# A change to a kernel

A Trainium2 kernel in Tile. Each change is traced through the code before it is run; then its result is given, and at the end why.

## The inputs

From the reference program:

~~~python
D_MODEL = 1024
BATCH = 1
SEQ = 2048
DEPTH = 1
D_MIX = D_MODEL
D_REC = D_MIX // 2
D_ATT = D_MIX - D_REC
N_LRU_BLOCKS = 8
LRU_BLOCK = D_REC // N_LRU_BLOCKS
LRU_C = 8.0
CONV_WIDTH = 4
HEAD_DIM = 64
N_HEADS = D_ATT // HEAD_DIM
DILATED_PATTERNS = ((128, 1), (512, 4), (2048, 16))
ROPE_THETA = 10000.0
NORM_EPS = 1e-6
NEG_INF = -1e30
D_IN_PROJ = 2 * D_REC + 4 * D_ATT
SPLIT_IDX = (D_REC, 2 * D_REC, 2 * D_REC + D_ATT, 2 * D_REC + 2 * D_ATT, 2 * D_REC + 3 * D_ATT)
kernel_name = 'hymba_rglru_dilated_attn_layer'
_drawn_inputs = setup_inputs
def setup_inputs(seed: int = 0) -> dict:
    key = jax.random.key(seed)
    ks = jax.random.split(key, 20)
    D = D_MODEL
    nrm = lambda k, shape, fan_in: jax.random.normal(k, shape, jnp.float32) * fan_in ** -0.5
    x = jax.random.normal(ks[0], (BATCH, SEQ, D), jnp.float32)
    c = jax.random.normal(ks[1], (BATCH, D), jnp.float32)
    offsets = jax.random.randint(ks[2], (BATCH, 1), 0, 4096, dtype=jnp.int32)
    positions = offsets + jnp.arange(SEQ, dtype=jnp.int32)[None, :]
    w_ada = nrm(ks[3], (DEPTH, D, 3 * D), D) * 0.5
    b_ada = 0.02 * jax.random.normal(ks[4], (DEPTH, 3 * D), jnp.float32)
    norm_pre = 1.0 + 0.1 * jax.random.normal(ks[5], (DEPTH, D), jnp.float32)
    norm_post = 1.0 + 0.1 * jax.random.normal(ks[6], (DEPTH, D), jnp.float32)
    w_in = nrm(ks[7], (DEPTH, D, D_IN_PROJ), D)
    conv_w = nrm(ks[8], (DEPTH, CONV_WIDTH, D_REC), CONV_WIDTH)
    conv_b = 0.02 * jax.random.normal(ks[9], (DEPTH, D_REC), jnp.float32)
    w_rg_a = nrm(ks[10], (DEPTH, N_LRU_BLOCKS, LRU_BLOCK, LRU_BLOCK), LRU_BLOCK)
    b_rg_a = 0.02 * jax.random.normal(ks[11], (DEPTH, D_REC), jnp.float32)
    w_rg_x = nrm(ks[12], (DEPTH, N_LRU_BLOCKS, LRU_BLOCK, LRU_BLOCK), LRU_BLOCK)
    b_rg_x = 0.02 * jax.random.normal(ks[13], (DEPTH, D_REC), jnp.float32)
    a_c = jax.random.uniform(ks[14], (DEPTH, D_REC), jnp.float32, 0.9, 0.999)
    a_base = a_c ** (1.0 / LRU_C)
    lru_lambda = jnp.log(a_base) - jnp.log1p(-a_base)
    norm_rec = 1.0 + 0.1 * jax.random.normal(ks[15], (DEPTH, D_REC), jnp.float32)
    norm_att = 1.0 + 0.1 * jax.random.normal(ks[16], (DEPTH, D_ATT), jnp.float32)
    w_out = nrm(ks[17], (DEPTH, D_MIX, D), D_MIX)
    return {'x': x, 'c': c, 'positions': positions, 'w_ada': w_ada, 'b_ada': b_ada,
            'norm_pre': norm_pre, 'norm_post': norm_post, 'w_in': w_in, 'conv_w': conv_w,
            'conv_b': conv_b, 'w_rg_a': w_rg_a, 'b_rg_a': b_rg_a, 'w_rg_x': w_rg_x,
            'b_rg_x': b_rg_x, 'lru_lambda': lru_lambda, 'norm_rec': norm_rec,
            'norm_att': norm_att, 'w_out': w_out}
def setup_inputs(seed=0):
    import zlib
    import numpy as np
    out = dict(_drawn_inputs(seed))
    spreads = {}
    factors = {'conv_b': 4.177,
     'b_rg_a': 52.13,
     'b_rg_x': 24.328,
     'norm_rec': 10.729,
     'norm_att': 4.854,
     'w_rg_a': 2.7}
    for name, (base, spread) in spreads.items():
        noise = np.random.default_rng([zlib.crc32(name.encode()), seed]).standard_normal(out[name].shape)
        drawn = base * np.exp(spread * noise) if base else spread * noise
        out[name] = __import__('jax').numpy.asarray(drawn.astype(out[name].dtype))
    for name, factor in factors.items():
        out[name] = (out[name] * factor).astype(out[name].dtype)
    return out
~~~

## The kernel

This version passes the check below. Parts that the changes do not touch are left out, as marked.

~~~python
import math
from contextlib import ExitStack
import concourse.bass as bass
import concourse.tile as tile
from concourse import mybir
F32 = mybir.dt.float32
F32R = mybir.dt.float32r
I32 = mybir.dt.int32
AF = mybir.ActivationFunctionType
ALU = mybir.AluOpType
AX = mybir.AxisListType
PSUM = bass.MemoryType.PSUM
DRAM = bass.MemoryType.DRAM
P = 128
T = 2048
D = 1024
KC = D // P
DR = 512
E_IN = 3072
NH = 8
CH = 512
# ... lines 22 to 24 left out
OXA, OGA, OQ, OK_, OV, OGB = 0, 512, 1024, 1536, 2048, 2560
VW = 65
# ... lines 27 to 29 left out
TWO_PI_2 = round((2.0 * math.pi - TWO_PI_1) / _q) * _q
TWO_PI_3 = 2.0 * math.pi - TWO_PI_1 - TWO_PI_2
INV_TWO_PI = 1.0 / (2.0 * math.pi)
MAGIC = 12582912.0
class Layer:
    def __init__(self, tc, io):
# ... lines 36 to 41 stand in the diff
        nc.sync.dma_start(self.ident, io["ident"])
        rows = ld.tile([80, P], F32, name="rows")
        r = 0
        spans = {}
        for name, n in (("c", 8), ("b_ada", 24), ("norm_pre", 8), ("conv_w", 16), ("conv_b", 4),
                        ("b_rg_a", 4), ("b_rg_x", 4), ("lru_lambda", 4), ("norm_rec", 4), ("norm_att", 4)):
            src = io[name]
            src = src.rearrange("a (k p) -> (a k) p", p=P) if len(src.shape) == 2 else \
# ... lines 50 to 52 left out
            r += n
        cp = ps.tile([P, 512], F32, name="cp", tag="mm")
        nc.tensor.transpose(cp[:, 0:80], rows, self.ident[0:80, 0:80])
        self.cols = pool.tile([P, 80], F32, name="cols")
        nc.vector.tensor_copy(self.cols, cp[:, 0:80])
# ... lines 58 to 69 stand in the diff
        nc.vector.memset(self.tiny, 2.0 ** -114)
        self.halfpi = pool.tile([P, 1], F32, name="halfpi")
        nc.vector.memset(self.halfpi, math.pi / 2)
        self.silu_c = pool.tile([P, KC], F32, name="silu_c")
        nc.scalar.activation(self.silu_c, self.col["c"], AF.Sigmoid)
        nc.vector.tensor_mul(self.silu_c, self.silu_c, self.col["c"])
        self.G = pool.tile([P, KC], F32, name="G")
        self.S = pool.tile([P, KC], F32, name="S")
        self.GP = pool.tile([P, D], F32, name="GP")
        self.ss_rec = pool.tile([P, T // P], F32, name="ss_rec")
        self.negc8 = pool.tile([P, 4], F32, name="negc8")
        self.c8 = pool.tile([P, 4], F32, name="c8")
    def softplus(self, ld):
        nc = self.nc
        lam = self.col["lru_lambda"]
        v = nc.vector
        az = ld.tile([P, 4], F32, name="az")
        v.tensor_scalar(az, lam, -1.0, None, ALU.mult)
        v.tensor_tensor(az, az, lam, ALU.max)
        y = ld.tile([P, 4], F32, name="spy")
        nc.scalar.activation(y, az, AF.Exp, scale=-1.0)
        d = ld.tile([P, 4], F32, name="spd")
        v.tensor_scalar(d, y, 2.0, None, ALU.add)
        v.reciprocal(d, d)
        s = ld.tile([P, 4], F32, name="sps")
        v.tensor_mul(s, y, d)
        s2 = ld.tile([P, 4], F32, name="sps2")
        v.tensor_mul(s2, s, s)
        acc = ld.tile([P, 4], F32, name="spacc")
        v.tensor_scalar(acc, s2, 1.0 / 17.0, 1.0 / 15.0, ALU.mult, ALU.add)
        for n in (13, 11, 9, 7, 5, 3, 1):
            v.tensor_mul(acc, acc, s2)
            v.tensor_scalar(acc, acc, 1.0 / n, None, ALU.add)
        v.tensor_mul(acc, acc, s)
        v.tensor_scalar(acc, acc, 2.0, None, ALU.mult)
        z = ld.tile([P, 4], F32, name="spz")
        v.tensor_scalar(z, lam, -1.0, 0.0, ALU.mult, ALU.max)
        v.tensor_add(acc, acc, z)
        v.tensor_scalar(self.c8, acc, LRU_C, None, ALU.mult)
        v.tensor_scalar(self.negc8, acc, -LRU_C, None, ALU.mult)
    def gate_weights(self, pool, ld):
# ... lines 111 to 117 stand in the diff
                    st[64 * two:64 * two + 64, :, 64 * two:64 * two + 64],
                    io[nm].rearrange("a (j two) p q -> two p (a j) q", two=2)[two])
            hi = pool.tile([P, 4, P], F32R, name=nm + "_h")
            lo = pool.tile([P, 4, P], F32R, name=nm + "_l")
# ... lines 122 to 153 stand in the diff
        nc.vector.memset(ones, 1.0)
        nc.sync.dma_start(self.GP, self.io["norm_post"].to_broadcast([P, D]))
        for half in range(2):
            gp = ps.tile([P, 512], F32, name="gp", tag="mm")
            for k in range(4):
                dg = ld.tile([P, P], F32, name="dg")
                nc.vector.tensor_scalar(dg, self.ident, g[:, 4 * half + k:4 * half + k + 1], None, ALU.mult)
                nc.tensor.matmul(gp[:, k * P:(k + 1) * P], lhsT=ones, rhs=dg, start=True, stop=True)
            sl = slice(half * 512, half * 512 + 512)
            nc.vector.tensor_tensor(self.GP[:, sl], gp, self.GP[:, sl], ALU.mult)
# ... lines 164 to 183 stand in the diff
        v.tensor_mul(cos, s, s)
# ... lines 185 to 197 stand in the diff
            nc.sync.dma_start(x, self.io["x"][0][r0:r0 + P, :])
            for n in range(2):
                sq = xp.tile([P, CH], F32, name="sq", tag="sq", bufs=1)
                nc.scalar.activation(sq, x[:, n * CH:(n + 1) * CH], AF.Square, accum_out=ss2[:, t, n:n + 1])
            xs.append(x)
        nc.vector.tensor_reduce(ss, ss2, AX.X, ALU.add)
        nc.scalar.activation(ss, ss, AF.Sqrt, scale=1.0 / D, bias=self.eps)
# ... lines 205 to 210 stand in the diff
                nc.tensor.transpose(pt[:, t * P:(t + 1) * P], xs[t][:, k * P:(k + 1) * P], self.ident)
            g, s = self.G[:, k:k + 1], self.S[:, k:k + 1]
            nc.scalar.activation(hh[:, k, :], pt, AF.Identity, scale=g, bias=s)
            hf = xp.tile([P, CH], F32, name="hf", tag="hf", bufs=2)
# ... lines 215 to 228 stand in the diff
                oh, ol = wh[:, kk, :], wl[:, kk, :]
                if rotary:
# ... lines 231 to 240 stand in the diff
        (wh, wl), (hh, hl) = w, h
        o = ps.tile([P, CH], F32, name=name, tag="mm")
        sl = slice(s * P, (s + 1) * P)
        for k in range(KC):
            nc.tensor.matmul(o, lhsT=wh[:, k, sl], rhs=hh[:, k, :], start=k == 0, stop=False)
            nc.tensor.matmul(o, lhsT=wh[:, k, sl], rhs=hl[:, k, :], start=False, stop=False)
            nc.tensor.matmul(o, lhsT=wl[:, k, sl], rhs=hh[:, k, :], start=False, stop=k == KC - 1)
        return o
    def tmajor(self, ps, w, h, t, name):
        nc = self.nc
        (wh, wl), (hh, hl) = w, h
        o = ps.tile([P, CH], F32, name=name, tag="mm")
        sl = slice(t * P, (t + 1) * P)
        for k in range(KC):
            nc.tensor.matmul(o[:, 0:256], lhsT=hh[:, k, sl], rhs=wh[:, k, :], start=k == 0, stop=False)
# ... lines 256 to 380 stand in the diff
        for s in range(2):
            nc.sync.dma_start(kl[64 * s:64 * s + 64, :].bitcast(F32),
                              self.qk_s["k"][2 * pr + s, 1].rearrange("two c t -> (two c) t"))
        outs = [op.tile([P, 16, 2, 66], F32, name=f"o{p}") for p in range(3)]
        vts = []
        for s in range(2):
# ... lines 387 to 389 left out
            for half in range(2):
                rows = slice(64 * half, 64 * half + 64)
                nc.sync.dma_start(qs[rows, :].bitcast(F32), self.qk_s["q"][h, half ^ s].rearrange("two c t -> (two c) t"))
                nc.sync.dma_start(kh[rows, :].bitcast(F32), self.qk_s["k"][h, 0].rearrange("two c t -> (two c) t"))
            hi = slice(64 * s, 64 * s + 64)
            for p in range(3):
# ... lines 396 to 410 left out
                elif p == 1:
                    units = [(4 * n + r, slice(512 * n + r, 512 * n + 512, 4),
                              slice(512 * max(n - 1, 0) + r, 512 * n + 512, 4), 4 * max(n - 1, 0) + r, 4 * n + r)
                             for n in range(4) for r in range(4)]
                else:
                    units = [(r, slice(r, T, 16), slice(r, T, 16), r, r) for r in range(16)]
                for g in self.groups(units):
# ... lines 418 to 427 stand in the diff
                self.transposed(wk, ps, todo[i - lag1])
            if 0 <= i - lag2:
                ctx = todo[i - lag2]
                if "args" in ctx:
                    self.values(wk, ps, ctx)
                else:
                    self.store_pair(ctx["pair"], ctx["outs"])
    def store_pair(self, pr, outs):
        nc = self.nc
        for p in range(3):
            src = outs[p]
            dst = self.o_s[p][:, 2 * pr:2 * pr + 2, :]
# ... lines 440 to 459 left out
        g, qs, kh, kl, hi, vt, out, s = ctx["args"]
        sp = ps.tile([P, 512], F32, name="sp", tag="s")
        for (b, qsl, ksl, bp, bc), o, n in g:
# ... lines 463 to 491 left out
        g, qs, kh, kl, hi, vt, out, s = ctx["args"]
        pT = ctx["pT"]
        pv = ps.tile([P, 4, 66], F32, name="pvo", tag="pv")
        for k, ((b, qsl, ksl, bp, bc), o, n) in enumerate(g):
# ... lines 496 to 514 left out
        nc.scalar.activation(out, ss, AF.Sqrt, scale=1.0 / n, bias=self.eps)
        nc.vector.reciprocal(out, out)
    def final_tile(self, ld, wk, ps, b, out):
        nc = self.nc
        v = nc.vector
        r0 = b * P
        rows = slice(r0, r0 + P)
# ... lines 522 to 524 left out
        gb = ld.tile([P, DR], F32, name="gbt")
        nc.sync.dma_start(gb, self.gb_s[rows, :])
        ya = ld.tile([P, 2, 4, P], F32R, name="yat")
        for kind in range(2):
            nc.sync.dma_start(ya[:, kind].bitcast(F32), self.y_s[kind, :, rows].rearrange("(j p) t -> p j t", p=P))
        x = ld.tile([P, D], F32, name="xt")
        nc.sync.dma_start(x, self.io["x"][0][rows, :])
        ra = wk.tile([P, 1], F32, name="ra")
# ... lines 533 to 566 left out
        sq = wk.tile([P, D], F32, name="fsq")
        nc.scalar.activation(sq[:, 0:DR], y, AF.Square, accum_out=ssb)
        self.rsqrt_mean(ssb, ssb, DR)
        py = ps.tile([P, 512], F32, name="pyT", tag="tr")
        for j in range(4):
            nc.tensor.transpose(py[:, j * P:(j + 1) * P], y[:, j * P:(j + 1) * P], self.ident)
        yh = wk.tile([P, 4, P], F32R, name="ybh")
        yl = wk.tile([P, 4, P], F32R, name="ybl")
        nc.scalar.copy(yh.rearrange("p j t -> p (j t)"), py)
        v.tensor_tensor(yl.rearrange("p j t -> p (j t)"), py, yh.rearrange("p j t -> p (j t)").bitcast(F32), ALU.subtract)
        for n in range(2):
            pb = ps.tile([P, 512], F32, name="pmixb", tag="mm")
            sl = slice(n * 512, n * 512 + 512)
# ... lines 580 to 582 left out
                nc.tensor.matmul(pb, lhsT=yl[:, j], rhs=self.wo_h[:, 4 + j, sl], start=False, stop=j == 3)
            v.scalar_tensor_tensor(mixa[:, sl], pb, ssb, mixa[:, sl], ALU.mult, ALU.add)
        ssm = wk.tile([P, 1], F32, name="ssm")
        nc.scalar.activation(sq, mixa, AF.Square, accum_out=ssm)
        self.rsqrt_mean(ssm, ssm, D)
# ... lines 588 to 600 stand in the diff
            self.y_s = dr.tile([2, DR, T], F32R, name="y_s").bitcast(F32)
            self.o_s = [dr.tile([T, NH, 66], F32, name=f"o_s{p}") for p in range(3)]
            halo = const.tile([P, 4, 3], F32, name="halo")
# ... lines 604 to 664 stand in the diff
        self.last = pools[-1][0]
        self.i = 0
    def tile(self, shape, dt, name, tag):
        if tag == "mm":
            pool = self.turn[self.i % len(self.turn)]
            self.i += 1
            return pool.tile(shape, dt, name=name, tag=tag, bufs=sum(p is pool for p in self.turn))
        return self.last.tile(shape, dt, name=name, tag=tag, bufs=2)
_INS = ["x", "c", "positions", "w_ada", "b_ada", "norm_pre", "norm_post", "w_in", "conv_w", "conv_b",
        "w_rg_a", "b_rg_a", "w_rg_x", "b_rg_x", "lru_lambda", "norm_rec", "norm_att", "w_out"]
def _constants():
    import numpy as np
    ident = np.eye(P, dtype=np.float32)
# ... lines 678 to 684 stand in the diff
def kernel(**inputs):
    import numpy as np
    import concourse.bacc as bacc
    from concourse.bass_utils import run_bass_kernel_spmd
    nc = bacc.Bacc("TRN2", target_bir_lowering=False, num_devices=1)
    arrays, io = {}, {}
    named = {n: np.ascontiguousarray(inputs[n]) for n in _INS}
    named.update(_constants())
    for name, a in named.items():
        arrays[f"in_{name}"] = a
        io[name] = nc.dram_tensor(f"in_{name}", a.shape, mybir.dt.from_np(a.dtype), kind="ExternalInput").ap()
# ... lines 696 to 700 left out
~~~

## The check

Each version is built for the chip and then run in the instruction-level simulator with its race detector on. The run must end, and the outputs must be finite and agree with the reference within bounds. A version can fail by a data race, a semaphore race, a deadlock, NaN or inf, wrong values, a read of memory that it has not written, or a refusal by the build. The simulator fills memory that was never written with NaN and refuses most reads of bytes that still belong to an earlier tile. Tile gives a tile its slot at its first write; tiles of one tag take their slots in the order in which the code first writes them, while other ready work may be reordered; a deadlock over slots is found when the kernel is built. The race detector takes semaphore waits and drains, with what follows from them, as order. Queue order serves between TensorE's matmuls and transposes, except in the row-tile case below; on another engine it does not order a compute instruction's write after an earlier compute instruction's read, whatever the distance. It also counts as data races, when nothing orders them, two engines on one PSUM bank and 32-partition quadrant, reads included; two matmuls from different row tiles of one tiling mode into one bank and quadrant; and two Pool instructions in which different Q7 cores both read or both write the same 16 partitions, the cores being counted from each operand's start partition. A wait on an engine's compute instruction covers its earlier compute instructions. Most reads of SBUF or PSUM bytes last written under another tensor's name are refused, padding included.

## Change 1, to the kernel above

~~~diff
--- before.py
+++ after.py
@@ -36,6 +36,16 @@
         self.tc = tc
         self.nc = tc.nc
         self.io = io
+        self.now = 0
+        self.later = []
+    def defer(self, steps, fn):
+        self.later.append((self.now + steps, fn))
+    def tick(self, n=1):
+        self.now += n
+        due = [f for t, f in self.later if t <= self.now]
+        self.later = [(t, f) for t, f in self.later if t > self.now]
+        for f in due:
+            f()
     def constants(self, pool, ld, ps):
         nc, io = self.nc, self.io
         self.ident = pool.tile([P, P], F32, name="ident")
@@ -58,12 +68,10 @@
         self.col = {k: self.cols[:, a:a + n] for k, (a, n) in spans.items()}
         self.freq = pool.tile([P, 1], F32, name="freq")
         nc.sync.dma_start(self.freq, io["freq"])
-        self.mask = pool.tile([P, 512], F32, name="mask")
+        self.mask = pool.tile([P, 256], F32, name="mask")
         nc.sync.dma_start(self.mask, io["mask"])
-        self.onez = pool.tile([P, 8], F32, name="onez")
-        for h in range(4):
-            nc.vector.memset(self.onez[:, 2 * h:2 * h + 1], 1.0)
-            nc.vector.memset(self.onez[:, 2 * h + 1:2 * h + 2], 0.0)
+        self.ones = pool.tile([P, 1], F32, name="ones")
+        nc.vector.memset(self.ones, 1.0)
         self.eps = pool.tile([P, 1], F32, name="eps")
         nc.vector.memset(self.eps, EPS)
         self.tiny = pool.tile([P, 1], F32, name="tiny")
@@ -111,7 +119,7 @@
         nc, io = self.nc, self.io
         self.gw = {}
         for nm in ("w_rg_a", "w_rg_x"):
-            st = ld.tile([P, 4, P], F32, name=nm + "_st", tag="gst")
+            st = ld.tile([P, 4, P], F32, name=nm + "_st", tag="xc")
             nc.vector.memset(st, 0.0)
             for two in range(2):
                 nc.sync.dma_start(
@@ -122,32 +130,47 @@
             nc.vector.tensor_copy(hi, st)
             nc.vector.tensor_tensor(lo, st, hi.bitcast(F32), ALU.subtract)
             self.gw[nm] = (hi, lo)
-    def ada_cols(self, wada, ps, part, tag):
-        nc = self.nc
-        acc = ps.tile([P, 512], F32, name=f"ada{part}", tag=tag)
-        for e4 in range(4):
-            w = wada.tile([P, KC, 256], F32, name="wada", tag="wh" if e4 % 2 else "wl")
-            nc.sync.dma_start(
-                w, self.io["w_ada"][0][:, part * D + e4 * 256:part * D + (e4 + 1) * 256].rearrange(
+    def ada_scale_shift(self, hp, tags, ps, ld):
+        nc = self.nc
+        ba = self.col["b_ada"]
+        acc = [ps.tile([P, 512], F32, name=f"ada{n}", tag="mm") for n in range(2)]
+        sc = ld.tile([P, KC], F32, name="sc")
+        for e in range(2):
+            for part in (1, 0):
+                w = hp.tile([P, KC, 512], F32, name="wada", tag=tags[part])
+                col = part * D + e * 512
+                for k4 in range(2):
+                    nc.sync.dma_start(
+                        w[:, 4 * k4:4 * k4 + 4], self.io["w_ada"][0][k4 * 512:(k4 + 1) * 512, col:col + 512].rearrange(
+                            "(k p) e -> p k e", p=P))
+                for s in range(4):
+                    j = 4 * e + s
+                    for k in range(KC):
+                        nc.tensor.matmul(acc[part][:, j:j + 1], lhsT=w[:, k, s * P:(s + 1) * P],
+                                         rhs=self.silu_c[:, k:k + 1], start=k == 0, stop=k == KC - 1)
+                sl = slice(4 * e, 4 * e + 4)
+                if part:
+                    nc.vector.tensor_add(sc[:, sl], acc[1][:, sl], ba[:, KC + 4 * e:KC + 4 * e + 4])
+                    nc.vector.scalar_tensor_tensor(self.G[:, sl], sc[:, sl], 1.0, self.col["norm_pre"][:, sl],
+                                                   ALU.add, ALU.mult)
+                else:
+                    nc.vector.tensor_add(self.S[:, sl], acc[0][:, sl], ba[:, sl])
+    def ada_gate(self, wp, ps, ld):
+        nc = self.nc
+        a = ps.tile([P, 512], F32, name="ada2", tag="mm")
+        for e in range(4):
+            w = []
+            for k4 in range(2):
+                st = wp.tile([P, 4, 256], F32, name="wst", bufs=self.wst_bufs)
+                col = 2 * D + e * 256
+                nc.sync.dma_start(st, self.io["w_ada"][0][k4 * 512:(k4 + 1) * 512, col:col + 256].rearrange(
                     "(k p) e -> p k e", p=P))
+                w.append(st)
             for s in range(2):
-                j = 2 * e4 + s
+                j = 2 * e + s
                 for k in range(KC):
-                    nc.tensor.matmul(acc[:, j:j + 1], lhsT=w[:, k, s * P:(s + 1) * P],
+                    nc.tensor.matmul(a[:, j:j + 1], lhsT=w[k // 4][:, k % 4, s * P:(s + 1) * P],
                                      rhs=self.silu_c[:, k:k + 1], start=k == 0, stop=k == KC - 1)
-        return acc
-    def ada_scale_shift(self, wada, ps, ld):
-        nc = self.nc
-        ba = self.col["b_ada"]
-        a = self.ada_cols(wada, ps, 1, "mm")
-        sc = ld.tile([P, KC], F32, name="sc")
-        nc.vector.tensor_add(sc, a[:, 0:KC], ba[:, KC:2 * KC])
-        nc.vector.scalar_tensor_tensor(self.G, sc, 1.0, self.col["norm_pre"], ALU.add, ALU.mult)
-        b = self.ada_cols(wada, ps, 0, "mm")
-        nc.vector.tensor_add(self.S, b[:, 0:KC], ba[:, 0:KC])
-    def ada_gate(self, wada, ps, ld):
-        nc = self.nc
-        a = self.ada_cols(wada, ps, 2, "mm")
         g = ld.tile([P, KC], F32, name="gcol")
         nc.vector.tensor_add(g, a[:, 0:KC], self.col["b_ada"][:, 2 * KC:3 * KC])
         ones = ld.tile([P, P], F32, name="onesq")
@@ -164,20 +187,20 @@
     def trig(self, pool, wk, c):
         nc = self.nc
         v = nc.vector
-        pi = wk.tile([P, CH], I32, name="pos_i", tag="tr0")
+        pi = wk.tile([P, CH], I32, name="pos_i", tag="ac")
         nc.sync.dma_start(pi, self.io["positions"][:, c * CH:(c + 1) * CH].to_broadcast([P, CH]))
-        a = wk.tile([P, CH], F32, name="ang", tag="tr1")
+        a = wk.tile([P, CH], F32, name="ang", tag="bs")
         v.tensor_copy(a, pi)
         v.tensor_scalar(a, a, self.freq, None, ALU.mult)
-        n = wk.tile([P, CH], F32, name="turns", tag="tr2")
+        n = wk.tile([P, CH], F32, name="turns", tag="as_")
         v.tensor_scalar(n, a, INV_TWO_PI, MAGIC, ALU.mult, ALU.add)
         v.tensor_scalar(n, n, MAGIC, None, ALU.subtract)
         for part in (TWO_PI_1, TWO_PI_2, TWO_PI_3):
             v.scalar_tensor_tensor(a, n, -part, a, ALU.mult, ALU.add)
-        s = wk.tile([P, CH], F32, name="sin_h", tag="tr2")
+        s = wk.tile([P, CH], F32, name="sin_h", tag="as_")
         nc.scalar.activation(s, a, AF.Sin, scale=0.5)
         nc.scalar.activation(a, a, AF.Abs)
-        ch = wk.tile([P, CH], F32, name="cos_h", tag="tr3")
+        ch = wk.tile([P, CH], F32, name="cos_h", tag="bc")
         nc.scalar.activation(ch, a, AF.Sin, scale=-0.5, bias=self.halfpi)
         cos = pool.tile([P, CH], F32, name=f"cos{c}", tag="cos", bufs=2)
         sin = pool.tile([P, CH], F32, name=f"sin{c}", tag="sin", bufs=2)
@@ -185,13 +208,11 @@
         v.tensor_scalar(cos, cos, -2.0, 1.0, ALU.mult, ALU.add)
         v.scalar_tensor_tensor(sin, s, 2.0, ch, ALU.mult, ALU.mult)
         return cos, sin
-    def prep(self, hpool, tag, xp, sm, ps, c):
-        nc = self.nc
-        hh = hpool.tile([P, KC, CH], F32R, name=f"hh{c}", tag=tag + "h")
-        hl = hpool.tile([P, KC, CH], F32R, name=f"hl{c}", tag=tag + "l")
+    def prep_x(self, xp, c):
+        nc = self.nc
         xs = []
-        ss2 = sm.tile([P, 4, 2], F32, name="ss2")
-        ss = sm.tile([P, 4], F32, name="ss")
+        ss2 = xp.tile([P, 4, 2], F32, name="ss2", tag="ss2", bufs=1)
+        ss = xp.tile([P, 4], F32, name="ss", tag="ss", bufs=1)
         for t in range(4):
             x = xp.tile([P, D], F32, name="x", tag="x")
             r0 = c * CH + t * P
@@ -205,6 +226,11 @@
         nc.vector.reciprocal(ss, ss)
         for t in range(4):
             nc.vector.tensor_scalar(xs[t], xs[t], ss[:, t:t + 1], None, ALU.mult)
+        return xs
+    def prep_h(self, hpool, tag, xp, ps, xs, c):
+        nc = self.nc
+        hh = hpool.tile([P, KC, CH], F32R, name=f"hh{c}", tag=tag + "h")
+        hl = hpool.tile([P, KC, CH], F32R, name=f"hl{c}", tag=tag + "l")
         for k in range(KC):
             pt = ps.tile([P, CH], F32, name="xT", tag="tr")
             for t in range(4):
@@ -215,14 +241,14 @@
             nc.vector.tensor_scalar(hf, pt, g, s, ALU.mult, ALU.add)
             nc.gpsimd.tensor_tensor(hl[:, k, :], hf, hh[:, k, :].bitcast(F32), ALU.subtract)
         return hh, hl
-    def weights(self, wp, col, rotary=False, src=None, scale=None):
+    def weights(self, wp, wst, col, rotary=False):
         nc = self.nc
         wh = wp.tile([P, KC, 256], F32R, name="wh")
         wl = wp.tile([P, KC, 256], F32R, name="wl")
         for k4 in range(2):
-            st = wp.tile([P, 4, 256], F32, name="wst", bufs=self.wst_bufs)
+            st = wst.tile([P, 4, 256], F32, name="wst", bufs=self.wst_bufs)
             rows = slice(k4 * 512, (k4 + 1) * 512)
-            nc.sync.dma_start(st, (src or self.io["w_in"])[0][rows, col:col + 256].rearrange("(k p) e -> p k e", p=P))
+            nc.sync.dma_start(st, self.io["w_in"][0][rows, col:col + 256].rearrange("(k p) e -> p k e", p=P))
             for k in range(4):
                 kk = 4 * k4 + k
                 i = st[:, k, :]
@@ -231,10 +257,9 @@
                     i = i.rearrange("p (h two c) -> p two h c", two=2, c=32)
                     oh = oh.rearrange("p (two h c) -> p two h c", two=2, c=32)
                     ol = ol.rearrange("p (two h c) -> p two h c", two=2, c=32)
-                if scale is not None:
-                    nc.vector.tensor_scalar(st[:, k, :], st[:, k, :], scale(kk), None, ALU.mult)
                 nc.vector.tensor_copy(oh, i)
-                nc.gpsimd.tensor_tensor(ol, i, oh.bitcast(F32), ALU.subtract)
+                eng = nc.vector if kk % 3 == 2 else nc.gpsimd
+                eng.tensor_tensor(ol, i, oh.bitcast(F32), ALU.subtract)
         return wh, wl
     def fmajor(self, ps, w, h, s, name):
         nc = self.nc
@@ -256,125 +281,140 @@
             nc.tensor.matmul(o[:, 0:256], lhsT=hh[:, k, sl], rhs=wl[:, k, :], start=False, stop=False)
             nc.tensor.matmul(o[:, 0:256], lhsT=hl[:, k, sl], rhs=wh[:, k, :], start=False, stop=k == KC - 1)
         return o
-    def qk_group(self, wp, rw, ps, hs, which, quad, chunks):
-        nc = self.nc
-        w = self.weights(wp, (OQ if which == "q" else OK_) + 256 * quad, rotary=True)
-        for c in chunks:
-            cos, sin = self.cs[c]
-            a = self.fmajor(ps, w, hs[c], 0, "pa")
-            b = self.fmajor(ps, w, hs[c], 1, "pb")
-            ac = rw.tile([P, CH], F32, name="ac")
-            bs = rw.tile([P, CH], F32, name="bs")
-            as_ = rw.tile([P, CH], F32, name="as_")
-            bc = rw.tile([P, CH], F32, name="bc")
-            nc.vector.tensor_tensor(ac, a, cos, ALU.mult)
-            nc.vector.tensor_tensor(as_, a, sin, ALU.mult)
-            nc.vector.tensor_tensor(bs, b, sin, ALU.mult)
-            nc.vector.tensor_tensor(bc, b, cos, ALU.mult)
-            nc.gpsimd.tensor_tensor(ac, ac, bs, ALU.subtract)
-            nc.vector.tensor_tensor(bc, bc, as_, ALU.add)
-            for part, f in ((0, ac), (1, bc)):
-                hi = rw.tile([P, CH], F32R, name="rhi")
-                lo = rw.tile([P, CH], F32R, name="rlo")
-                nc.scalar.copy(hi, f)
-                nc.gpsimd.tensor_tensor(lo, f, hi.bitcast(F32), ALU.subtract)
-                for kind, tl in ((0, hi), (1, lo)):
-                    nc.sync.dma_start(
-                        self.qk_s[which][4 * quad:4 * quad + 4, kind, part, :, c * CH:(c + 1) * CH],
-                        tl.bitcast(F32))
-    def v_group(self, wp, rw, ps, hs, quad, chunks):
-        nc = self.nc
-        w = self.weights(wp, OV + 256 * quad)
-        for c in chunks:
+    def qk(self, rw, ps, h, w, which, quad, c):
+        nc = self.nc
+        cos, sin = self.cs[c]
+        ac = rw.tile([P, CH], F32, name="ac")
+        bs = rw.tile([P, CH], F32, name="bs")
+        as_ = rw.tile([P, CH], F32, name="as_")
+        bc = rw.tile([P, CH], F32, name="bc")
+        a = self.fmajor(ps, w, h, 0, "pa")
+        nc.vector.tensor_tensor(ac, a, cos, ALU.mult)
+        nc.vector.tensor_tensor(as_, a, sin, ALU.mult)
+        self.tick()
+        b = self.fmajor(ps, w, h, 1, "pb")
+        nc.vector.tensor_tensor(bs, b, sin, ALU.mult)
+        nc.vector.tensor_tensor(bc, b, cos, ALU.mult)
+        nc.gpsimd.tensor_tensor(ac, ac, bs, ALU.subtract)
+        nc.vector.tensor_tensor(bc, bc, as_, ALU.add)
+        for part, f in ((0, ac), (1, bc)):
+            hi = rw.tile([P, CH], F32R, name="rhi")
+            lo = rw.tile([P, CH], F32R, name="rlo")
+            nc.scalar.copy(hi, f)
+            eng = nc.gpsimd if part else nc.vector
+            eng.tensor_tensor(lo, f, hi.bitcast(F32), ALU.subtract)
+            for kind, tl in ((0, hi), (1, lo)):
+                nc.sync.dma_start(
+                    self.qk_s[which][4 * quad:4 * quad + 4, kind, part, :, c * CH:(c + 1) * CH], tl.bitcast(F32))
+        self.tick()
+    def v(self, rw, ps, h, w, quad, c):
+        nc = self.nc
+        for t in range(4):
+            o = self.tmajor(ps, w, h, t, "pv")
+            vr = rw.tile([P, 4, VW], F32, name="vr", bufs=2)
+            nc.scalar.copy(vr[:, :, 0:64], o[:, 0:256].rearrange("p (h d) -> p h d", d=64))
+            nc.gpsimd.memset(vr[:, :, 64:65], 1.0)
+            r0 = c * CH + t * P
+            nc.sync.dma_start(self.v_s[r0:r0 + P, 4 * quad:4 * quad + 4, :], vr)
+            if t % 2:
+                self.tick()
+    def gb(self, rw, ps, h, w, half, c):
+        nc = self.nc
+        for t in range(4):
+            o = self.tmajor(ps, w, h, t, "pgb")
+            sg = rw.tile([P, 256], F32, name="sgb", bufs=2)
+            nc.scalar.activation(sg, o[:, 0:256], AF.Sigmoid)
+            nc.vector.tensor_tensor(sg, sg, o[:, 0:256], ALU.mult)
+            r0 = c * CH + t * P
+            nc.sync.dma_start(self.gb_s[r0:r0 + P, 256 * half:256 * half + 256], sg)
+            if t % 2:
+                self.tick()
+                yield
+    def conv(self, rp, ps, h, w, j, c):
+        nc, v = self.nc, self.nc.vector
+        cw = self.col["conv_w"]
+        o = self.fmajor(ps, w, h, j % 2, "pxa")
+        xr = rp.tile([P, CH + 3], F32, name="xr")
+        nc.scalar.copy(xr[:, 3:], o)
+        if c == 0:
+            v.memset(xr[:, 0:3], 0.0)
+        else:
+            v.tensor_copy(xr[:, 0:3], self.halo[j])
+        v.tensor_copy(self.halo[j], xr[:, CH:CH + 3])
+        xc = rp.tile([P, CH], F32, name="xc")
+        nc.scalar.activation(xc, o, AF.Identity, scale=cw[:, 12 + j:13 + j], bias=self.col["conv_b"][:, j:j + 1])
+        for k in range(3):
+            v.scalar_tensor_tensor(xc, xr[:, k:k + CH], cw[:, 4 * k + j:4 * k + j + 1], xc, ALU.mult, ALU.add)
+        xh = rp.tile([P, CH], F32R, name="xh")
+        xl = rp.tile([P, CH], F32R, name="xl")
+        v.tensor_copy(xh, xc)
+        nc.gpsimd.tensor_tensor(xl, xc, xh.bitcast(F32), ALU.subtract)
+        self.tick()
+        return {"j": j, "c": c, "rp": rp, "xc": xc, "xh": xh, "xl": xl}
+    def lru_gates(self, ps, u):
+        nc = self.nc
+        j = u["j"]
+        for nm in ("w_rg_a", "w_rg_x"):
+            gh, gl = self.gw[nm]
+            g = ps.tile([P, CH], F32, name="g_" + nm, tag="mm")
+            nc.tensor.matmul(g, lhsT=gh[:, j, :], rhs=u["xh"], start=True, stop=False)
+            nc.tensor.matmul(g, lhsT=gh[:, j, :], rhs=u["xl"], start=False, stop=False)
+            nc.tensor.matmul(g, lhsT=gl[:, j, :], rhs=u["xh"], start=False, stop=True)
+            u[nm] = g
+    def ga(self, ps, h, wg, u):
+        og = self.fmajor(ps, wg, h, u["j"] % 2, "pga")
+        u["ga"] = u["rp"].tile([P, CH], F32, name="ga")
+        self.nc.scalar.copy(u["ga"], og)
+        self.tick()
+    def lru(self, ps, us):
+        nc, v = self.nc, self.nc.vector
+        for u in us:
+            j, rp = u["j"], u["rp"]
+            for nm, bn, t in (("w_rg_a", "b_rg_a", "r"), ("w_rg_x", "b_rg_x", "i")):
+                u[t] = rp.tile([P, CH], F32, name="gate_" + t)
+                nc.scalar.activation(u[t], u[nm], AF.Sigmoid, bias=self.col[bn][:, j:j + 1])
+            u["sg"] = rp.tile([P, CH], F32, name="a")
+            nc.scalar.activation(u["sg"], u["ga"], AF.Sigmoid)
+            v.tensor_tensor(u["ga"], u["ga"], u["sg"], ALU.mult)
+            nc.gpsimd.tensor_tensor(u["i"], u["i"], u["xc"], ALU.mult)
+        for u in us:
+            j, rp = u["j"], u["rp"]
+            u["a"] = rp.tile([P, CH], F32, name="a")
+            nc.scalar.activation(u["a"], u["r"], AF.Exp, scale=self.negc8[:, j:j + 1])
+            nc.scalar.activation(u["r"], u["r"], AF.Tanh, scale=self.c8[:, j:j + 1])
+            u["m"] = rp.tile([P, CH], F32, name="m")
+            nc.scalar.activation(u["m"], u["a"], AF.Square)
+            v.scalar_tensor_tensor(u["m"], u["m"], 1.0, u["r"], ALU.add, ALU.mult)
+        for u in us:
+            j, c, rp, m, a = u["j"], u["c"], u["rp"], u["m"], u["a"]
+            nc.scalar.activation(m, m, AF.Sqrt, bias=self.tiny)
+            v.tensor_tensor(m, m, u["i"], ALU.mult)
+            y = u["i"]
+            v.tensor_tensor_scan(y, a, m, 0.0 if c == 0 else self.hlast[j], ALU.mult, ALU.add)
+            v.tensor_copy(self.hlast[j], y[:, CH - 1:CH])
+            v.tensor_tensor(y, y, u["ga"], ALU.mult)
+            yh = rp.tile([P, CH], F32R, name="yh", tag="xh")
+            yl = rp.tile([P, CH], F32R, name="yl", tag="xl")
+            nc.scalar.copy(yh, y)
+            nc.gpsimd.tensor_tensor(yl, y, yh.bitcast(F32), ALU.subtract)
+            for kind, tl in ((0, yh), (1, yl)):
+                nc.sync.dma_start(self.y_s[kind, j * P:(j + 1) * P, c * CH:(c + 1) * CH], tl.bitcast(F32))
+            sq = u["r"]
+            nc.scalar.activation(sq, y, AF.Square)
+        self.defer(2, lambda: self.lru_norms(ps, us))
+    def lru_norms(self, ps, us):
+        nc, v = self.nc, self.nc.vector
+        pss = ps.tile([P, CH], F32, name="pss", tag="mm")
+        for n, u in enumerate(us):
             for t in range(4):
-                o = self.tmajor(ps, w, hs[c], t, "pv")
-                ov = o[:, 0:256].rearrange("p (h d) -> p h d", d=64)
-                vr = rw.tile([P, 4, VW], F32, name="vr")
-                nc.scalar.copy(vr[:, :, 0:64], ov)
-                nc.vector.memset(vr[:, :, 64:65], 1.0)
-                r0 = c * CH + t * P
-                nc.sync.dma_start(self.v_s[r0:r0 + P, 4 * quad:4 * quad + 4, :], vr)
-    def gb_group(self, wp, rw, ps, hs, half, chunks):
-        nc = self.nc
-        w = self.weights(wp, OGB + 256 * half)
-        for c in chunks:
-            for t in range(4):
-                o = self.tmajor(ps, w, hs[c], t, "pgb")
-                sg = rw.tile([P, 256], F32, name="sgb")
-                nc.scalar.activation(sg, o[:, 0:256], AF.Sigmoid)
-                nc.vector.tensor_tensor(sg, sg, o[:, 0:256], ALU.mult)
-                r0 = c * CH + t * P
-                nc.sync.dma_start(self.gb_s[r0:r0 + P, 256 * half:256 * half + 256], sg)
-    def rec_group(self, wp, rw, ps, hs, pair, chunks, gtag, stag):
-        nc = self.nc
-        v = nc.vector
-        w = self.weights(wp, OXA + 256 * pair)
-        wg = self.weights(wp, OGA + 256 * pair)
-        cw = self.col["conv_w"]
-        for c in chunks:
-            for s in range(2):
-                j = 2 * pair + s
-                o = self.fmajor(ps, w, hs[c], s, "pxa")
-                xr = rw.tile([P, CH + 3], F32, name="xr")
-                nc.scalar.copy(xr[:, 3:], o)
-                if c == 0:
-                    v.memset(xr[:, 0:3], 0.0)
-                else:
-                    v.tensor_copy(xr[:, 0:3], self.halo[j])
-                v.tensor_copy(self.halo[j], xr[:, CH:CH + 3])
-                xc = rw.tile([P, CH], F32, name="xc")
-                nc.scalar.activation(xc, o, AF.Identity, scale=cw[:, 12 + j:13 + j], bias=self.col["conv_b"][:, j:j + 1])
-                for k in range(3):
-                    v.scalar_tensor_tensor(xc, xr[:, k:k + CH], cw[:, 4 * k + j:4 * k + j + 1], xc, ALU.mult, ALU.add)
-                xh = rw.tile([P, CH], F32R, name="xh")
-                xl = rw.tile([P, CH], F32R, name="xl")
-                v.tensor_copy(xh, xc)
-                nc.gpsimd.tensor_tensor(xl, xc, xh.bitcast(F32), ALU.subtract)
-                gts = []
-                for nm, bn in (("w_rg_a", "b_rg_a"), ("w_rg_x", "b_rg_x")):
-                    gh, gl = self.gw[nm]
-                    g = ps.tile([P, CH], F32, name="g_" + nm, tag=gtag)
-                    nc.tensor.matmul(g, lhsT=gh[:, j, :], rhs=xh, start=True, stop=False)
-                    nc.tensor.matmul(g, lhsT=gh[:, j, :], rhs=xl, start=False, stop=False)
-                    nc.tensor.matmul(g, lhsT=gl[:, j, :], rhs=xh, start=False, stop=True)
-                    gt = rw.tile([P, CH], F32, name="gt_" + nm)
-                    nc.scalar.activation(gt, g, AF.Sigmoid, bias=self.col[bn][:, j:j + 1])
-                    gts.append(gt)
-                r, i = gts
-                og = self.fmajor(ps, wg, hs[c], s, "pga")
-                sg = rw.tile([P, CH], F32, name="sga")
-                nc.scalar.activation(sg, og, AF.Sigmoid)
-                v.tensor_tensor(sg, sg, og, ALU.mult)
-                a = rw.tile([P, CH], F32, name="a")
-                nc.scalar.activation(a, r, AF.Exp, scale=self.negc8[:, j:j + 1])
-                nc.scalar.activation(r, r, AF.Tanh, scale=self.c8[:, j:j + 1])
-                m = rw.tile([P, CH], F32, name="m")
-                nc.scalar.activation(m, a, AF.Square)
-                v.scalar_tensor_tensor(m, m, 1.0, r, ALU.add, ALU.mult)
-                nc.scalar.activation(m, m, AF.Sqrt, bias=self.tiny)
-                nc.gpsimd.tensor_tensor(i, i, xc, ALU.mult)
-                v.tensor_tensor(m, m, i, ALU.mult)
-                y = rw.tile([P, CH], F32, name="y")
-                v.tensor_tensor_scan(y, a, m, 0.0 if c == 0 else self.hlast[j], ALU.mult, ALU.add)
-                v.tensor_copy(self.hlast[j], y[:, CH - 1:CH])
-                v.tensor_tensor(y, y, sg, ALU.mult)
-                yh = rw.tile([P, CH], F32R, name="yh", tag="xh")
-                yl = rw.tile([P, CH], F32R, name="yl", tag="xl")
-                nc.scalar.copy(yh, y)
-                nc.gpsimd.tensor_tensor(yl, y, yh.bitcast(F32), ALU.subtract)
-                for kind, tl in ((0, yh), (1, yl)):
-                    nc.sync.dma_start(self.y_s[kind, j * P:(j + 1) * P, c * CH:(c + 1) * CH], tl.bitcast(F32))
-                sq = rw.tile([P, CH], F32, name="ysq", tag="sga")
-                nc.scalar.activation(sq, y, AF.Square)
-                pss = ps.tile([P, CH], F32, name="pss", tag=stag)
-                for t in range(4):
-                    nc.tensor.matmul(pss[:, t:t + 1], lhsT=sq[:, t * P:(t + 1) * P], rhs=self.onez[:, 0:1],
-                                     start=True, stop=True)
-                dst = self.ss_rec[:, 4 * c:4 * c + 4]
-                if j == 0:
-                    v.tensor_copy(dst, pss[:, 0:4])
-                else:
-                    v.tensor_tensor(dst, dst, pss[:, 0:4], ALU.add)
+                nc.tensor.matmul(pss[:, t:t + 1], lhsT=u["r"][:, t * P:(t + 1) * P], rhs=self.ones,
+                                 start=n == 0, stop=n == len(us) - 1)
+        c = us[0]["c"]
+        dst = self.ss_rec[:, 4 * c:4 * c + 4]
+        if us[0]["j"] == 0:
+            v.tensor_copy(dst, pss[:, 0:4])
+        else:
+            v.tensor_tensor(dst, dst, pss[:, 0:4], ALU.add)
     def attention_pair(self, ap, op, pr):
         nc = self.nc
         kl = ap.tile([P, T], F32R, name="kl", bufs=1)
@@ -418,10 +458,12 @@
                     yield {"n": self.count, "args": (g, qs, kh, kl, hi, vts[p], outs[p], s)}
                     self.count += 1
         yield {"pair": pr, "outs": outs}
-    def attention(self, ap, wk, op, ps, pairs):
+    def attention(self, ap, wk, op, ps, pairs, filler, every):
         todo = [ctx for pr in pairs for ctx in self.attention_pair(ap, op, pr)]
         lag1, lag2 = 2, 3
         for i in range(len(todo) + lag2):
+            if i % every == 0:
+                next(filler, None)
             if i < len(todo) and "args" in todo[i]:
                 self.scores(wk, ps, todo[i])
             if 0 <= i - lag1 < len(todo) and "args" in todo[i - lag1]:
@@ -588,13 +630,32 @@
         v.scalar_tensor_tensor(mixa, mixa, ssm, self.GP, ALU.mult, ALU.mult)
         nc.gpsimd.tensor_tensor(mixa, mixa, x, ALU.add)
         nc.sync.dma_start(out[0][rows, :], mixa)
+    def late(self, ps, h, wp, wst, rp, c):
+        for pair in range(2):
+            w = self.weights(wp, wst, OXA + 256 * pair)
+            us = []
+            for s in range(2):
+                us.append(self.conv(rp[s], ps, h, w, 2 * pair + s, c))
+                yield
+            w = self.weights(wp, wst, OGA + 256 * pair)
+            for s in range(2):
+                self.ga(ps, h, w, us[s])
+                self.lru_gates(ps, us[s])
+                yield
+            self.lru(ps, us)
+        for half in range(2):
+            w = self.weights(wp, wst, OGB + 256 * half)
+            yield from self.gb(wst, ps, h, w, half, c)
+        self.tick(2)
     def run(self, out):
         tc, nc = self.tc, self.nc
         self.wst_bufs = 3
         with ExitStack() as top:
-            const = top.enter_context(tc.tile_pool(name="const", bufs=1))
-            dr = top.enter_context(tc.tile_pool(name="dr", bufs=1, space=DRAM))
-            psm = top.enter_context(tc.tile_pool(name="psm", bufs=2, space=PSUM))
+            def pool(stack, name, bufs=1, **kw):
+                return stack.enter_context(tc.tile_pool(name=name, bufs=bufs, **kw))
+            const = pool(top, "const")
+            dr = pool(top, "dr", space=DRAM)
+            psm = pool(top, "psm", space=PSUM)
             self.qk_s = {n: dr.tile([NH, 2, 2, 32, T], F32R, name=n + "_s").bitcast(F32) for n in "qk"}
             self.v_s = dr.tile([T, NH, VW], F32, name="v_s")
             self.gb_s = dr.tile([T, DR], F32, name="gb_s")
@@ -604,61 +665,96 @@
             hlast = const.tile([P, 4], F32, name="hlast")
             self.halo = [halo[:, j, :] for j in range(4)]
             self.hlast = [hlast[:, j:j + 1] for j in range(4)]
-            with ExitStack() as proj:
-                gwp = proj.enter_context(tc.tile_pool(name="gwp", bufs=1))
-                wp = proj.enter_context(tc.tile_pool(name="wp", bufs=2))
-                rec = proj.enter_context(tc.tile_pool(name="rec", bufs=1))
-                h0p = proj.enter_context(tc.tile_pool(name="h0p", bufs=1))
-                with ExitStack() as p1:
-                    h1p = p1.enter_context(tc.tile_pool(name="h1p", bufs=1))
-                    psx = p1.enter_context(tc.tile_pool(name="psx", bufs=2, space=PSUM))
-                    rw = p1.enter_context(tc.tile_pool(name="rw", bufs=1))
-                    xp = p1.enter_context(tc.tile_pool(name="xp", bufs=4))
-                    tg = p1.enter_context(tc.tile_pool(name="tg", bufs=1))
-                    with tc.tile_pool(name="ld", bufs=1) as ld:
-                        self.constants(const, ld, psm)
-                        self.ada_scale_shift(wp, psm, ld)
-                        self.softplus(ld)
-                        self.gate_weights(gwp, ld)
-                        self.ada_gate(wp, psm, ld)
-                    cosp = p1.enter_context(tc.tile_pool(name="cosp", bufs=1))
-                    ps2 = Banks((psm, 2), (psx, 4))
-                    self.cs = {}
-                    hs = {}
+            right = top.enter_context(ExitStack())
+            wst = pool(right, "wst", side="right")
+            gwp = pool(right, "gwp", side="right")
+            wpa = pool(right, "wpa", side="right")
+            reca = pool(right, "reca", side="right")
+            h1p = pool(right, "h1p", side="right")
+            with ExitStack() as p1:
+                psx = pool(p1, "psx", space=PSUM)
+                wpb = pool(p1, "wpb")
+                recb = pool(p1, "recb")
+                h0p = pool(p1, "h0p")
+                rw = pool(p1, "rw")
+                cosp = pool(p1, "cosp", 2)
+                xp = pool(p1, "xp", 4)
+                ps = Banks((psm, 2), (psx, 4))
+                hs, self.cs = {}, {}
+                def slot(c):
+                    return (h1p, "s1") if c % 2 else (h0p, "s0")
+                def prep(c):
+                    self.cs[c] = self.trig(cosp, rw, c)
+                    hs[c] = self.prep_h(*slot(c), xp, ps, self.prep_x(xp, c), c)
+                with tc.tile_pool(name="ld", bufs=1) as ld:
+                    self.constants(const, ld, ps)
+                    xs = self.prep_x(xp, 0)
+                    wq = self.weights(wpa, wst, OQ, rotary=True)
+                    wk = self.weights(wpb, wst, OK_, rotary=True)
+                    self.softplus(ld)
+                    self.cs[0] = self.trig(cosp, rw, 0)
+                    self.ada_scale_shift(h1p, ("s1h", "s1l"), ps, ld)
+                    hs[0] = self.prep_h(*slot(0), xp, ps, xs, 0)
+                    self.gate_weights(gwp, reca)
                     for half in range(2):
-                        chunks = (2 * half, 2 * half + 1)
-                        for c in chunks:
-                            self.cs[c] = self.trig(cosp, tg, c)
-                            hp, tag = (h0p, "s0") if c in (0, 3) else (h1p, f"s{c}")
-                            hp, tag = (h0p, "s0") if c in (0, 3) else (h1p, "s1")
-                            hs[c] = self.prep(hp, tag, xp, tg, ps2, c)
+                        c0, c1 = 2 * half, 2 * half + 1
+                        recs = (c0, c1) if half == 0 else (c0,)
                         for quad in range(2):
-                            self.qk_group(wp, rw, ps2, hs, "q", quad, chunks)
-                            self.qk_group(wp, rw, ps2, hs, "k", quad, chunks)
-                        for quad in range(2):
-                            self.v_group(wp, rw, ps2, hs, quad, chunks)
+                            if half or quad:
+                                wq = self.weights(wpa, wst, OQ + 256 * quad, rotary=True)
+                                wk = self.weights(wpb, wst, OK_ + 256 * quad, rotary=True)
+                            for c in (c0, c1):
+                                self.qk(rw, ps, hs[c], wq, "q", quad, c)
+                                if c == c0 and quad == 0:
+                                    prep(c1)
+                                self.qk(rw, ps, hs[c], wk, "k", quad, c)
+                        if half == 0:
+                            self.ada_gate(wst, ps, ld)
+                        wv = [self.weights(wp, wst, OV + 256 * q) for q, wp in enumerate((wpa, wpb))]
+                        for c in (c0, c1):
+                            for q in range(2):
+                                self.v(rw, ps, hs[c], wv[q], q, c)
                         for pair in range(2):
-                            self.rec_group(wp, rec, ps2, hs, pair, chunks, "mm", "mm")
-                        for hf in range(2):
-                            self.gb_group(wp, rw, ps2, hs, hf, chunks)
+                            wx = self.weights(wpa, wst, OXA + 256 * pair)
+                            wg = self.weights(wpb, wst, OGA + 256 * pair)
+                            for c in recs:
+                                us = [self.conv(rp, ps, hs[c], wx, 2 * pair + s, c)
+                                      for s, rp in enumerate((reca, recb))]
+                                for u in us:
+                                    self.ga(ps, hs[c], wg, u)
+                                    self.lru_gates(ps, u)
+                                self.lru(ps, us)
+                        wb = [self.weights(wp, wst, OGB + 256 * q) for q, wp in enumerate((wpa, wpb))]
+                        for c in recs:
+                            for q in range(2):
+                                for _ in self.gb(wst, ps, hs[c], wb[q], q, c):
+                                    pass
+                            if c == 0:
+                                prep(2)
+                    self.tick(4)
             with ExitStack() as at:
-                ap = at.enter_context(tc.tile_pool(name="ap", bufs=2))
-                wk = at.enter_context(tc.tile_pool(name="wk", bufs=3))
-                op = at.enter_context(tc.tile_pool(name="op", bufs=1))
-                psa = at.enter_context(tc.tile_pool(name="psa", bufs=2, space=PSUM))
-                ps3 = Banks((psm, 2), (psa, 0))
+                kw = {"reuse_waits": "tile"}
+                ap = pool(at, "ap", 2, **kw)
+                wk = pool(at, "wk", 3, **kw)
+                op = pool(at, "op", **kw)
+                psa = pool(at, "psa", 2, space=PSUM, **kw)
+                ps = Banks((psm, 2), (psa, 0))
                 self.count = 0
-                self.attention(ap, wk, op, ps3, range(4))
+                filler = self.late(ps, hs[3], wpa, wst, (reca, reca), 3)
+                self.attention(ap, wk, op, ps, range(4), filler, 9)
+                for _ in filler:
+                    pass
+            right.close()
             with ExitStack() as fin:
-                wop = fin.enter_context(tc.tile_pool(name="wop", bufs=1))
-                stp = fin.enter_context(tc.tile_pool(name="stp", bufs=2))
-                ld = fin.enter_context(tc.tile_pool(name="fld", bufs=2))
-                wk = fin.enter_context(tc.tile_pool(name="fwk", bufs=2))
-                psf = fin.enter_context(tc.tile_pool(name="psf", bufs=2, space=PSUM))
+                wop = pool(fin, "wop", side="right")
+                stp = pool(fin, "stp", 2, side="right")
+                ld = pool(fin, "fld", 2)
+                wk = pool(fin, "fwk", 2)
+                psf = pool(fin, "psf", 2, space=PSUM)
                 self.out_weights(wop, stp)
-                ps4 = Banks((psm, 2), (psf, 4))
+                ps = Banks((psm, 2), (psf, 4))
                 for b in range(T // P):
-                    self.final_tile(ld, wk, ps4, b, out)
+                    self.final_tile(ld, wk, ps, b, out)
 class Banks:
     def __init__(self, *pools):
         self.turn = [p for p, n in pools for _ in range(n)]
@@ -678,7 +774,7 @@
     freq = (10000.0 ** (-np.arange(32) / 32)).astype(np.float32)
     i = np.arange(P)[:, None]
     j = np.arange(P)[None, :]
-    mask = np.zeros((P, 512), np.float32)
+    mask = np.zeros((P, 256), np.float32)
     mask[:, 0:128] = np.where(j >= i, 0.0, -1e30)
     mask[:, 128:256] = np.where(j <= i, 0.0, -1e30)
     return {"ident": ident, "freq": np.tile(freq, 4)[:, None].copy(), "mask": mask}
~~~

### Trace

1. The diff, hunk by hunk.
- `defer`/`tick`: a Python-time list of delayed closures.
- `constants`: mask is 256 columns wide, `onez` becomes `ones` [P,1].
- `gate_weights`: staging moves to tag `xc` (pool `reca`).
- `ada_*`: two `mm` banks, weight tiles under tags `s1h`/`s1l`, gate weights under `wst`.
- `trig`: tags `ac`, `bs`, `as_`, `bc` of `rw`.
- `prep` splits into `prep_x` and `prep_h`.
- `weights`: staging pool is a parameter, every third low part goes to the vector engine.
- Projection groups become `qk`, `v`, `gb`, `conv`, `lru_gates`, `ga`, `lru`, `lru_norms`.
- `attention` gains a filler generator, and `late` is new.
- `run`: right-side pools, chunk 3's recurrence and gate moved into attention.
- The constant mask is narrowed.

2. Mask. The host array is `np.zeros((P, 256))` and the tile is `[P, 256]`, so the DMA shapes agree. The attention lines that read the mask are left out, so their indices cannot be tested here.

3. Space in the projection phase, per partition, small tiles padded to 32 B.
- const: 512+320+1024+4096+64+64+11·32 = 6432.
- Right side: wst 3·4096+2·1024 = 14336; gwp 8192; wpa 16384; reca 2080+8·2048 = 18464; h1p 32768. Sum 90144.
- Left side: wpb 16384; recb 18464; h0p 32768; rw 12288+2·1056 = 14400; cosp 8192; xp 16384+32+32+2048+4096 = 22592; ld 512+224+32+32+512+512 = 1824. Sum 114624.
- Total 211200. The Trainium skill's SBUF page gives about 208 KiB usable. It fits by about 1,600 B. The attention total needs left-out lines.

4. PSUM in projection: `Banks((psm, 2), (psx, 4))` gives 6 `mm` banks, plus 2 for `tr` in `psx`: 8 banks. In attention `Banks((psm, 2), (psa, 0))` makes `turn` two entries of `psm`, so `mm` has 2 banks.

5. `ada_scale_shift`. Is a finished column lost when the next column starts? Column j runs k = 0..7 to completion before column j+1 issues `start=k == 0`. A start clears bits, not data, so finished columns survive. Both `acc` tiles are read after their columns are written. The `s1h`/`s1l` weight tiles are [P,8,512] F32, 16384 B, equal to hh/hl. `hs[0]` is in `h0p`, so it does not compete with them. Closed.

6. `gate_weights` staging under `xc` in `reca`: 4·128·4 = 2048 B, equal to `xc`. It is written and read before any `conv`. Closed.

7. `trig` shares `ac`, `bs`, `as_`, `bc` with `qk`. `prep(c1)` runs between two complete `qk` calls, so each user has finished in code order before the next begins. `n` and `s` both use `as_`; `s` reads `a`, not `n`, and `n` is last read before `s` is first written. Closed.

8. The deferred norms. `self.defer(2, ...)` keeps `u["r"]` live past `lru`. In the projection, the next `lru` is preceded by two `conv` calls, one `tick` each, so the second tick fires `lru_norms` before `gate_r` is asked for again. After the final recurrence `gb` ticks. In `late`, two `conv` calls tick too, and `gb` ticks at the end. No norm is dropped. Closed.

9. Accumulation inside `lru_norms`. `us` has two members. The issue order is n=0: t=0,1,2,3, all with `start=n == 0` true; then n=1: t=0,1,2,3 with start false. All write columns 0..3 of one bank on 128 partitions. By the Trainium skill's PSUM page, a first matmul clears the written bits of the whole 2 KiB bank over the quadrants it writes.
- After n=0,t=0: bit 0 set. After t=1: only bit 1. After t=3: only bit 3.
- n=1,t=0 has start false and bit 0 clear: it overwrites, so channel block j's sum is replaced by block j+1's. The same holds for t=1 and t=2.
- n=1,t=3 finds its bit set and adds.
So three of every four 128-row tiles lose blocks 0 and 2 of the sum of squares in `ss_rec`. About half the sum is missing, which makes the recurrent branch roughly 1.4 times too large relative to the attention branch. The final norm cannot undo a changed ratio. This is a numerical fault whenever the program runs on a chip.

10. Recurrence slots in the projection: `enumerate((reca, recb))` gives each member its own pool. In `reca`, tag `a` is written as `sg`(u0) then `a`(u0). `sg` is last read by `v.tensor_tensor(u["ga"], u["ga"], u["sg"], ALU.mult)`, which needs only u0. `recb` does the same for u1. No cycle here.

11. The same code in `late`: the call passes `(reca, reca)`, and `reca` was made by `pool(right, "reca", side="right")` with `bufs=1`. Do two units fit in one slot per tag? Take pair 0, u0 (j=0) and u1 (j=1).
- `xc`: u1's waits for `u["i"]*u["xc"]` of u0. The scheduler may bring that forward, since u0's gates need only u0's data. pxa(u1) holds one `mm` bank and the other serves pga(u0), g_a(u0) and g_x(u0) in turn. This tag alone need not block.
- `ga`: u0's tile is last read in the third loop of `lru`, by `v.tensor_tensor(y, y, u["ga"], ALU.mult)`. u1's tile is first written by `self.nc.scalar.copy(u["ga"], og)` and needs that release.
- `a`: the first writes in code order are sg(u0), sg(u1), a(u0), a(u1), because the first loop finishes both units before the second loop starts.

12. Closing the chain of step 11:
- ga(u1) waits for the release of ga(u0).
- That release waits for y(u0), produced by `v.tensor_tensor_scan(y, a, m, ...)`, which reads a(u0).
- a(u0) comes after sg(u1) in tag `a`, with one slot.
- sg(u1) is `nc.scalar.activation(u["sg"], u["ga"], AF.Sigmoid)` on u1, which reads ga(u1).
This is a circle. Could reordering break it, by writing a(u0) ahead of sg(u1)? First writes within a tag follow code order, so it cannot. Could a second buffer exist? None of these `rp.tile` calls gives `bufs`, and `recb` left with `p1`. The circle stands, and slot deadlocks are found at build.

13. Remaining places. `hs[3]` is in `h1p`, which is open until `right.close()`, so its read in `late` is valid. Halo and `hlast` for chunk 3 come from chunk 2, whose `recs` entry is `(c0,)` with c0=2. GpSimd operands in the new code are all SBUF, `vr`, `xc`, `ac` and `yl` among them. The remaining filler is drained before `final_tile`, so `gb_s` and `y_s` are complete there.

14. Ranking. Two faults hold on every schedule: the slot circle in `late`, and the lost partial sums of step 9. The circle is met during the build, before any value exists, so the forecast is a deadlock. If slot allocation somehow escaped it, wrong values would follow on a chip.

Verdict before the run: it deadlocks (chance of passing: 2 in 100).

### Result

The version deadlocked.

~~~text
DeadlockException: Deadlock detected!
Tile g_w_rg_x_6521 (needed by I-6522, InstMatmult from kernel.py::360) is waiting for a slot of tag 'mm' of pool 'psm' (bufs=2); all of that tag's slots are held by g_w_rg_a_6517, pga_6490.
Tile ga_6515 (needed by I-6516, InstTensorCopy from kernel.py::367) is waiting for a slot of tag 'ga' (without tag= or offset=, a tile's tag is its name) of pool 'reca' (bufs=1); all of that tag's slots are held by ga_6249.
Tile gate_r_6782 (needed by I-6783, InstActivation from kernel.py::375) is waiting for a slot of tag 'gate_r' (without tag= or offset=, a tile's tag is its name) of pool 'reca' (bufs=1); all of that tag's slots are held by gate_r_6774.
Tile wh_7387 (needed by I-7391, InstTensorCopy from kernel.py::260) is waiting for a slot of tag 'wh' (without tag= or offset=, a tile's tag is its name) of pool 'wpa' (bufs=1); all of that tag's slots are held by wh_6826.
Tile wst_8031 (needed by I-8032, InstDMACopy from kernel.py::251) is waiting for a slot of tag 'wst' (without tag= or offset=, a tile's tag is its name) of pool 'wst' (bufs=3); all of that tag's slots are held by wst_7389, wst_7399, wst_8021.
Tile ra_10875 (needed by I-10876, InstActivation from kernel.py::557) is waiting for a slot of tag 'ra' (without tag= or offset=, a tile's tag is its name) of pool 'fwk' (bufs=2); all of that tag's slots are held by ra_10641, ra_10758.
Tile yat_10870 (needed by I-10871, InstDMACopy from kernel.py::571) is waiting for a slot of tag 'yat' (without tag= or offset=, a tile's tag is its name) of pool 'fld' (bufs=2); all of that tag's slots are held by yat_10636, yat_10753.
Tile xt_10873 (needed by I-10874, InstDMACopy from kernel.py::573) is waiting for a slot of tag 'xt' (without tag= or offset=, a tile's tag is its name) of pool 'fld' (bufs=2); all of that tag's slots are held by xt_10639, xt_10756.
[cut]
~~~

## Trying a fix

Steps 11 and 12 found this circle: `ga_6515`, the second unit's `ga` in `late`, waits for `ga_6249` in `reca`. `gate_r_6782` waits for `gate_r_6774`, so bank `g_w_rg_a_6517` stays held too. Step 9's `start` slip in `lru_norms` is mended as well. The message is cut.

~~~diff
--- before.py
+++ after.py
@@ -406,6 +406,6 @@
         nc, v = self.nc, self.nc.vector
         pss = ps.tile([P, CH], F32, name="pss", tag="mm")
-        for n, u in enumerate(us):
-            for t in range(4):
+        for t in range(4):
+            for n, u in enumerate(us):
                 nc.tensor.matmul(pss[:, t:t + 1], lhsT=u["r"][:, t * P:(t + 1) * P], rhs=self.ones,
                                  start=n == 0, stop=n == len(us) - 1)
@@ -642,6 +642,7 @@
                 self.ga(ps, h, w, us[s])
                 self.lru_gates(ps, us[s])
+                self.lru(ps, us[s:s + 1])
+                self.tick(2)
                 yield
-            self.lru(ps, us)
         for half in range(2):
             w = self.weights(wp, wst, OGB + 256 * half)
~~~

Each late unit now finishes its scan and norm before the next unit's `ga`, so `ga`, `a` and `gate_r` need one slot each, and `pss` precedes the next gates' banks. Tag `xh` is tight: `yh` of the first unit waits for the second unit's gate matmuls, which need no `yh`. Each `pss` column finishes before the next starts. No space is added. Faults in left-out attention lines remain the risk. Chance of passing: 77 in 100.

The patched version passed the check.

The run confirms that one slot per tag in `reca` serves `late` unit by unit; the patched version was not run on a chip. The patch cures the fault for the check and gives up `late`'s joint two-unit `lru`, with its activations grouped by function, and joint norms. "finishes its scan and norm before" holds in code order. The loop swap in `lru_norms` cures step 9's fault by the code, but no run tested it alone.

## Why change 1 failed

The deciding rule is the stated one for Tile: a slot is taken at the first write, in code order within a tag, and is freed only after the last access. Before the change, `rec_group` carried one unit from `xr` to `pss` before the next, so one slot per tag was enough.

The second fault has its own rule, from the Trainium skill's PSUM page: a start clears the written bits of the whole bank over its quadrants. Before the change each `pss` column had one matmul with `start=True, stop=True`, so no partial sum waited while another column started.

On a chip. The build stops while the instructions are being ordered, so no program exists and nothing reaches a chip.

The trace in hindsight. The forecast of a deadlock was right. Step 12 decided it, resting on step 11's order of first writes; the message confirms the `ga` wait, and its printed part names no wait in tag `a`. The space sum of step 3 recounts to 211200 B and the margin to about 1,600 B. Step 8 is incomplete: it checks only the next `lru`, and misses that in `late` the second `gate_r` is asked for inside the same `lru`, while the deferred joint norms still need the first. Those norms also need an `mm` bank for `pss`, behind the second unit's gate banks. Step 9's second fault is real by the code. The failing build stopped before it could show, and the patched version has `for t in range(4):` outermost. Steps 2 and 3 left the mask's readers and the attention space open because lines are left out; the patched version passed with both unchanged.

To carry over. When a stage is changed to carry two units through shared loops, check that each tag has slots for every unit that must be live at once, including tiles held by deferred readers, in every caller: pools that differ in one call may be the same single-slot pool in another. One slot still serves where the earlier tile's last access needs nothing that waits for the later tile: the patched `late` writes both units' `xc` in code order before the first unit's last read of `xc`, and passes.
